# A change to a kernel

A Trainium2 kernel in Tile. Each change is traced through the code before it is run; then its result is given, and at the end why.

## The inputs

From the reference program:

~~~python
D_MODEL = 1024
BATCH = 1
SEQ = 1024
DEPTH = 1
CHUNK = 64
Q_BLOCK = 128
HEAD_DIM = 64
FOX_HEADS = 8
SB_HEADS = 8
FOX_WIDTH = FOX_HEADS * HEAD_DIM
SB_WIDTH = SB_HEADS * HEAD_DIM
MIX_WIDTH = FOX_WIDTH + SB_WIDTH
IN_SPLITS = (FOX_WIDTH, FOX_WIDTH, FOX_WIDTH, FOX_WIDTH, FOX_HEADS,
             SB_WIDTH, SB_WIDTH, SB_WIDTH, SB_WIDTH)
IN_WIDTH = 4 * FOX_WIDTH + FOX_HEADS + 4 * SB_WIDTH
DEEPNORM_ALPHA = (2.0 * DEPTH) ** 0.25
DEEPNORM_BETA = (8.0 * DEPTH) ** -0.25
LN_EPS = 1e-5
kernel_name = "hybrid_fox_stickbreaking_deepnorm_adaln"
_drawn_inputs = setup_inputs
def setup_inputs(seed: int = 0) -> dict:
    key = jax.random.key(seed)
    ks = jax.random.split(key, 16)
    x = jax.random.normal(ks[0], (BATCH, SEQ, D_MODEL), jnp.float32)
    c = jax.random.normal(ks[1], (BATCH, D_MODEL), jnp.float32)
    w_ada = jax.random.normal(ks[2], (DEPTH, D_MODEL, 3 * D_MODEL), jnp.float32) * (0.5 * D_MODEL ** -0.5)
    b_ada = 0.02 * jax.random.normal(ks[3], (DEPTH, 3 * D_MODEL), jnp.float32)
    col_scale = []
    for idx, w in enumerate(IN_SPLITS):
        is_value = idx in (2, 6)
        col_scale.append(jnp.full((w,), DEEPNORM_BETA if is_value else 1.0, jnp.float32))
    col_scale = jnp.concatenate(col_scale)
    w_in = jax.random.normal(ks[4], (DEPTH, D_MODEL, IN_WIDTH), jnp.float32) * (D_MODEL ** -0.5) * col_scale
    b_f = 2.0 + 0.5 * jax.random.normal(ks[5], (DEPTH, FOX_HEADS), jnp.float32)
    w_out = jax.random.normal(ks[6], (DEPTH, MIX_WIDTH, D_MODEL), jnp.float32) * (MIX_WIDTH ** -0.5) * DEEPNORM_BETA
    ln_g = 1.0 + 0.02 * jax.random.normal(ks[7], (DEPTH, D_MODEL), jnp.float32)
    ln_b = 0.02 * jax.random.normal(ks[8], (DEPTH, D_MODEL), jnp.float32)
    return {"x": x, "c": c, "w_ada": w_ada, "b_ada": b_ada, "w_in": w_in, "b_f": b_f,
            "w_out": w_out, "ln_g": ln_g, "ln_b": ln_b}
def setup_inputs(seed=0):
    import zlib
    import numpy as np
    out = dict(_drawn_inputs(seed))
    spreads = {}
    factors = {'b_ada': 8.0, 'b_f': 64.0, 'ln_g': 8.19, 'ln_b': 8.56}
    for name, (base, spread) in spreads.items():
        noise = np.random.default_rng([zlib.crc32(name.encode()), seed]).standard_normal(out[name].shape)
        drawn = base * np.exp(spread * noise) if base else spread * noise
        out[name] = __import__('jax').numpy.asarray(drawn.astype(out[name].dtype))
    for name, factor in factors.items():
        out[name] = (out[name] * factor).astype(out[name].dtype)
    return out
~~~

## The kernel

This version passes the check below.

~~~python
from contextlib import ExitStack
import concourse.bass as bass
import concourse.tile as tile
from concourse import mybir
from concourse.masks import make_identity
from concourse._compat import with_exitstack
F32 = mybir.dt.float32
F32R = mybir.dt.float32r
AF = mybir.ActivationFunctionType
ALU = mybir.AluOpType
P = 128
SEQ = 1024
D = 1024
NB = 8
NPAIR = 8
HD = 64
EPS = 1e-5
ALPHA = 2.0 ** 0.25
SCALE = HD ** -0.5
MASKED = -1.0e30
BIG = 3.0e38
@with_exitstack
def tile_hybrid_layer(
    ctx: ExitStack,
    tc: tile.TileContext,
    x: bass.AP,
    c_t: bass.AP,
    b_ss: bass.AP,
    b_gate: bass.AP,
    w_ss: bass.AP,
    w_gate: bass.AP,
    w_qkg: bass.AP,
    w_v0: bass.AP,
    w_v: bass.AP,
    b_f: bass.AP,
    w_out: bass.AP,
    ln_g: bass.AP,
    ln_b: bass.AP,
    out: bass.AP,
):
    nc = tc.nc
    cp = ctx.enter_context(tc.tile_pool(name="const", bufs=1))
    sb = ctx.enter_context(tc.tile_pool(name="sb", bufs=1))
    ps = ctx.enter_context(tc.tile_pool(name="ps", bufs=1, space=bass.MemoryType.PSUM))
    dr = ctx.enter_context(tc.tile_pool(name="dr", bufs=1, space=bass.MemoryType.DRAM))
    def big(tag, bufs, name, dt=F32, shape=None):
        return sb.tile(shape or [P, 1024], dt, tag=tag, bufs=bufs, name=name)
    def att_tile(name, dt=F32):
        return big("att", 5, name, dt)
    def pt_tile(which, name, dt=F32R, shape=None):
        return big("pth" if which == 0 else "ptl", 3, name, dt, shape)
    def acc_tile(name):
        return ps.tile([P, 512], F32, tag="acc", bufs=2, name=name)
    def t_tile(name):
        return ps.tile([P, 512], F32, tag="T", bufs=2, name=name)
    def s_tile(name):
        return ps.tile([P, 2, 512], F32, tag="S", bufs=2, name=name)
    ident = cp.tile([P, P], F32, tag="ident", name="ident")
    make_identity(nc, ident)
    tri = cp.tile([P, P], F32, tag="tri", name="tri")
    nc.gpsimd.memset(tri, 1.0)
    nc.gpsimd.affine_select(out=tri, in_=tri, pattern=[[1, P]], base=0,
                            channel_multiplier=-1, compare_op=ALU.is_ge, fill=0.0)
    ones = cp.tile([P, P], F32, tag="ones", name="ones")
    nc.gpsimd.memset(ones, 1.0)
    mhalf = cp.tile([P, 1], F32, tag="mhalf", name="mhalf")
    nc.gpsimd.memset(mhalf, -0.5)
    y_dr = dr.tile([NPAIR, P, SEQ], F32, tag="y_dr", name="y_dr")
    f_dr = dr.tile([8, SEQ], F32, tag="f_dr", name="f_dr")
    def load_w(key, src, n):
        r = sb.tile([P, 528], F32, tag="wraw", bufs=2, name=f"wr_{key}")
        nc.sync.dma_start(r[:, :n], src)
        return r
    def split_w(key, r, n):
        hi = sb.tile([P, 528], F32R, tag="whi", bufs=5, name=f"wh_{key}")
        lo = sb.tile([P, 528], F32R, tag="wlo", bufs=5, name=f"wl_{key}")
        nc.gpsimd.tensor_scalar(hi[:, :n], r[:, :n], 1.0, 1.0, op0=ALU.mult, op1=ALU.mult)
        nc.gpsimd.tensor_tensor(lo[:, :n], r[:, :n], hi.bitcast(F32)[:, :n], op=ALU.subtract)
        return hi, lo
    def fetch_half(p, m, h):
        r = load_w(f"{p}_{m}_{h}", w_qkg[p, m, h], 512)
        return split_w(f"{p}_{m}_{h}", r, 512)
    def fetch_m(p, m):
        return [fetch_half(p, m, h) for h in range(2)]
    wss_sb = []
    def load_ss(kb):
        t = sb.tile([P, NB, 256], F32, tag="v", bufs=3, name=f"wss_{kb}")
        nc.sync.dma_start(t, w_ss[kb])
        wss_sb.append(t)
    c_sb = cp.tile([P, NB], F32, tag="c_sb", name="c_sb")
    nc.sync.dma_start(c_sb, c_t)
    load_ss(0)
    xt = []
    def load_x(t):
        xi = att_tile(f"x_{t}") if t < 5 else pt_tile(0, f"x_{t}", F32)
        nc.sync.dma_start(xi, x[t * P:(t + 1) * P, :])
        xt.append(xi)
    for t in range(4):
        load_x(t)
    bss_sb = cp.tile([P, NB, 2], F32, tag="bss", name="bss_sb")
    nc.sync.dma_start(bss_sb, b_ss)
    M0 = (2, 0, 1)
    tiles0 = {m: [fetch_half(0, m, 0)] for m in M0[:2]}
    for t in range(4, NB):
        load_x(t)
    tiles0[1] = [fetch_half(0, 1, 0)]
    load_ss(1)
    load_ss(2)
    bf_sb = cp.tile([P, 8], F32, tag="bf", name="bf_sb")
    nc.sync.dma_start(bf_sb, b_f.to_broadcast([P, 8]))
    cm = cp.tile([P, NB], F32, tag="cm", name="cm")
    sc = cp.tile([P, NB], F32, tag="sc", name="sc")
    nc.scalar.activation(cm, c_sb, AF.Tanh, scale=0.5)
    nc.vector.scalar_tensor_tensor(sc, cm, 1.0, c_sb, op0=ALU.add, op1=ALU.mult)
    nc.vector.tensor_scalar(sc, sc, 0.5, None, op0=ALU.mult)
    def ln_stats(src, name):
        st = sb.tile([P, 2, 6], F32, tag="st", bufs=3, name=f"st_{name}")
        nc.vector.bn_stats(st[:, 0, :], src[:, 0:512])
        nc.vector.bn_stats(st[:, 1, :], src[:, 512:1024])
        mv = sb.tile([P, 2], F32, tag="mv", bufs=3, name=f"mv_{name}")
        nc.vector.bn_aggr(mv, st)
        rs = sb.tile([P, 2], F32, tag="rs", bufs=3, name=f"rs_{name}")
        nc.vector.tensor_scalar_add(rs[:, 0:1], mv[:, 1:2], EPS)
        nc.gpsimd.tensor_tensor(rs[:, 0:1], rs[:, 0:1], mhalf, op=ALU.pow)
        return mv, rs
    u_hi = [big(f"u{kb}", 1, f"uh_{kb}", F32R) for kb in range(NB)]
    u_lo = [big(f"v{kb}", 1, f"ul_{kb}", F32R) for kb in range(NB)]
    modc = cp.tile([P, NB, 2], F32, tag="modc", name="modc")
    def norm_x(t):
        mv, rs = ln_stats(xt[t], f"a{t}")
        nc.gpsimd.tensor_scalar(rs[:, 1:2], mv[:, 0:1], rs[:, 0:1], -1.0, op0=ALU.mult, op1=ALU.mult)
        nc.scalar.activation(xt[t], xt[t], AF.Identity, scale=rs[:, 0:1], bias=rs[:, 1:2])
    def mod_columns(kb):
        w = wss_sb[kb]
        mp = t_tile(f"mp_{kb}")
        if kb == 0:
            for s in range(2):
                for kt in range(NB):
                    nc.tensor.matmul(mp[:, s:s + 1], w[:, kt, s * P:(s + 1) * P], sc[:, kt:kt + 1],
                                     start=(kt == 0), stop=(kt == NB - 1))
        else:
            acc = sb.tile([P, 256], F32, tag="tm", bufs=2, name=f"macc_{kb}")
            nc.vector.tensor_scalar(acc, w[:, 0, :], sc[:, 0:1], None, op0=ALU.mult)
            for kt in range(1, NB):
                nc.vector.scalar_tensor_tensor(acc, w[:, kt, :], sc[:, kt:kt + 1], acc,
                                               op0=ALU.mult, op1=ALU.add)
            for s in range(2):
                nc.tensor.matmul(mp[:, s:s + 1], acc[:, s * P:(s + 1) * P], ones[:, 0:1],
                                 start=True, stop=True)
        nc.vector.tensor_tensor(modc[:, kb, :], mp[:, 0:2], bss_sb[:, kb, :], op=ALU.add)
        nc.vector.tensor_scalar_add(modc[:, kb, 0:1], modc[:, kb, 0:1], 1.0)
    u32 = {}
    def u_half(kb, h):
        if h == 0:
            u32[kb] = big("k", 3, f"u32_{kb}")
        s = slice(h * 512, h * 512 + 512)
        tp = t_tile(f"xT_{kb}_{h}")
        for j in range(4):
            nc.tensor.transpose(tp[:, j * P:(j + 1) * P], xt[4 * h + j][:, kb * P:(kb + 1) * P], ident)
        nc.scalar.activation(u32[kb][:, s], tp, AF.Identity,
                             scale=modc[:, kb, 0:1], bias=modc[:, kb, 1:2])
        nc.scalar.copy(u_hi[kb][:, s], u32[kb][:, s])
        eng = nc.vector if h == 0 or kb < 2 else nc.gpsimd
        eng.tensor_tensor(u_lo[kb][:, s], u32[kb][:, s], u_hi[kb].bitcast(F32)[:, s], op=ALU.subtract)
    def evac_q(p, ch, acc, qst):
        s = slice(ch * 512, ch * 512 + 512)
        for h in range(2):
            r = slice(h * HD, h * HD + HD)
            o = slice((1 - h) * HD, (1 - h) * HD + HD)
            nc.scalar.activation(qst[h][r, s], acc[r, :], AF.Copy, scale=SCALE)
            nc.vector.scalar_tensor_tensor(qst[h][o, s], acc[r, :], SCALE, qst[h].bitcast(F32)[r, s],
                                           op0=ALU.mult, op1=ALU.subtract)
    def evac_k(p, ch, acc, kst, klo):
        s = slice(ch * 512, ch * 512 + 512)
        for h in range(2):
            r = slice(h * HD, h * HD + HD)
            o = slice((1 - h) * HD, (1 - h) * HD + HD)
            nc.scalar.copy(kst[h][r, s], acc[r, :])
            kf = kst[h].bitcast(F32)
            nc.sync.dma_start(kf[o, s], kf[r, s])
            nc.vector.tensor_tensor(klo[r, s], acc[r, :], kf[r, s], op=ALU.subtract)
    def evac_g(p, ch, acc, sg):
        s = slice(ch * 512, ch * 512 + 512)
        e = sb.tile([P, 512], F32, tag="ge", bufs=1, name=f"ge_{p}_{ch}")
        nc.scalar.activation(e, acc, AF.Tanh, scale=0.5)
        nc.vector.scalar_tensor_tensor(sg[:, s], e, 1.0, acc, op0=ALU.add, op1=ALU.mult)
    def m_step(acc, tiles, kt, ch):
        hi, lo = tiles[kt // 4]
        c = slice((kt % 4) * P, (kt % 4) * P + P)
        s = slice(ch * 512, ch * 512 + 512)
        nc.tensor.matmul(acc, hi[:, c], u_hi[kt][:, s], start=(kt == 0), stop=False)
        nc.tensor.matmul(acc, hi[:, c], u_lo[kt][:, s], start=False, stop=False)
        nc.tensor.matmul(acc, lo[:, c], u_hi[kt][:, s], start=False, stop=(kt == NB - 1))
    qst, kst, klo, sgt, vt = {}, {}, {}, {}, {}
    def make_q(p):
        qst[p] = [big("q", 3, f"q_{p}_{h}", F32R) for h in range(2)]
    def make_k(p):
        kst[p] = [big("k", 3, f"k_{p}_{h}", F32R) for h in range(2)]
        klo[p] = big("kl", 2, f"kl_{p}", F32R)
    def make_g(p):
        sgt[p] = big("sg", 2, f"sg_{p}")
    def evac_m(p, m, ch, acc):
        if m == 0:
            evac_q(p, ch, acc, qst[p])
        elif m == 1:
            evac_k(p, ch, acc, kst[p], klo[p])
        else:
            evac_g(p, ch, acc, sgt[p])
    def gen_m(p, m):
        tiles = fetch_m(p, m)
        yield
        (make_q, make_k, make_g)[m](p)
        for ch in range(2):
            acc = acc_tile(f"m_{p}_{m}_{ch}")
            for kt in range(NB):
                m_step(acc, tiles, kt, ch)
                if kt == NB - 1:
                    evac_m(p, m, ch, acc)
                if kt % 2 == 1:
                    yield
    fsb = cp.tile([P, NB, 8], F32, tag="fsb", name="fsb")
    def gen_v(g):
        n = 264 if g == 0 else 256
        quarters = []
        for h in range(4):
            src = w_v0[h] if g == 0 else w_v[g - 1, h]
            quarters.append(split_w(f"v{g}_{h}", load_w(f"v{g}_{h}", src, 2 * n), 2 * n))
        yield
        for p in (2 * g, 2 * g + 1):
            vt[p] = sb.tile([P, NB, 256], F32R, tag="v", bufs=3, name=f"v_{p}")
        for t in range(NB):
            acc = acc_tile(f"v_{g}_{t}")
            ts_ = slice(t * P, (t + 1) * P)
            for kt in range(NB):
                hi, lo = quarters[kt // 2]
                s = slice((kt % 2) * n, (kt % 2) * n + n)
                nc.tensor.matmul(acc[:, :n], u_hi[kt][:, ts_], hi[:, s], start=(kt == 0), stop=False)
                nc.tensor.matmul(acc[:, :n], u_lo[kt][:, ts_], hi[:, s], start=False, stop=False)
                nc.tensor.matmul(acc[:, :n], u_hi[kt][:, ts_], lo[:, s], start=False, stop=(kt == NB - 1))
                if kt == 3:
                    yield
            for i in range(2):
                v4 = vt[2 * g + i].rearrange("p t (x c) -> p t x c", c=HD)
                a4 = acc[:, i * P:(i + 1) * P].rearrange("p (x c) -> p x c", c=HD)
                nc.scalar.copy(v4[:, t, 0::3, :], a4)
                nc.vector.tensor_tensor(v4[:, t, 1:3, :], a4, v4.bitcast(F32)[:, t, 0::3, :],
                                        op=ALU.subtract)
            if g == 0:
                nc.vector.tensor_tensor(fsb[:, t, :], acc[:, 256:264], bf_sb, op=ALU.add)
            yield
    def forget_logs():
        ff = fsb.rearrange("p t h -> p (t h)")
        ab = cp.tile([P, 64], F32, tag="fab", name="fab")
        lf = cp.tile([P, NB, 8], F32, tag="flf", name="flf")
        l2 = lf.rearrange("p t h -> p (t h)")
        pre = cp.tile([P, NB, 8], F32, tag="fpre", name="fpre")
        nc.vector.scalar_tensor_tensor(ab, ff, -1.0, ff, op0=ALU.mult, op1=ALU.max)
        nc.scalar.activation(ab, ab, AF.Exp, scale=-1.0)
        nc.scalar.activation(ab, ab, AF.Ln, bias=1.0)
        nc.vector.scalar_tensor_tensor(l2, ff, 0.0, ab, op0=ALU.min, op1=ALU.subtract)
        nc.vector.memset(pre[:, 0, :], 0.0)
        for t in range(1, NB):
            nc.vector.tensor_tensor(pre[:, t, :], pre[:, t - 1, :], lf[:, t - 1, :], op=ALU.add)
        return lf, pre
    def forget_rows(lf, pre):
        fp = s_tile("fcum")
        for t in range(NB):
            o = fp[:8, t // 4, (t % 4) * P:(t % 4) * P + P]
            nc.tensor.matmul(o, lf[:, t, :], tri, start=True, stop=False)
            nc.tensor.matmul(o, pre[:, t, :], ones, start=False, stop=True)
        fr = att_tile("frow")[:8, :]
        nc.scalar.activation(fr.rearrange("p (a b) -> p a b", a=2), fp[:8], AF.Copy, scale=-1.0)
        nc.sync.dma_start(f_dr, fr)
    fb = {}
    def load_fb(hh):
        fb[hh] = att_tile(f"fb_{hh}")
        nc.sync.dma_start(fb[hh], f_dr[hh:hh + 1, :].to_broadcast([P, SEQ]))
    st_w, st_pt = {}, {}
    def att_scores(u):
        p, h, i = u
        ke = (i + 1) * P
        ns = 1 if ke <= 512 else 2
        w = ke // ns
        r = slice(h * HD, h * HD + HD)
        qs = slice(i * P, i * P + P)
        dg = slice(ke - P, ke)
        if p < 4:
            f = fb[2 * p + h]
            nc.gpsimd.affine_select(out=f[:, dg], in_=f[:, dg], pattern=[[-1, P]], base=0,
                                    channel_multiplier=1, compare_op=ALU.is_ge, fill=MASKED)
        S = s_tile(f"S_{p}_{h}_{i}")
        for s in range(ns):
            ks = slice(s * w, s * w + w)
            nc.tensor.matmul(S[:, s, :w], qst[p][h][:, qs], kst[p][h][:, ks], start=True, stop=False)
            nc.tensor.matmul(S[:, s, :w], qst[p][h][r, qs], klo[p][r, ks], start=False, stop=True)
        v3 = lambda a: a[:, :ke].rearrange("p (a b) -> p a b", a=ns)
        if p < 4:
            a = att_tile(f"a_{p}_{h}_{i}")
            nm = sb.tile([P, 1], F32, tag="nm", bufs=4, name=f"nm_{p}_{h}_{i}")
            l = sb.tile([P, 1], F32, tag="l", bufs=4, name=f"l_{p}_{h}_{i}")
            nc.vector.tensor_tensor_reduce(out=v3(a), in0=S[:, :ns, :w], in1=v3(f),
                                           op0=ALU.add, op1=ALU.min, scale=-1.0, scalar=BIG,
                                           accum_out=nm)
            nc.scalar.activation(a[:, :ke], a[:, :ke], AF.Exp, scale=-1.0, bias=nm, accum_out=l)
            nc.vector.reciprocal(l, l)
            nc.gpsimd.tensor_scalar(a[:, :ke], a[:, :ke], l, 1.0, op0=ALU.mult, op1=ALU.mult)
            st_w[u] = a
        else:
            kp = att_tile(f"kp_{p}_{h}_{i}")
            be = att_tile(f"be_{p}_{h}_{i}")
            nc.scalar.activation(v3(kp), S[:, :ns, :w], AF.Sigmoid, scale=-1.0)
            nc.scalar.activation(v3(be), S[:, :ns, :w], AF.Sigmoid)
            for a, fill in ((kp, 1.0), (be, 0.0)):
                nc.gpsimd.affine_select(out=a[:, dg], in_=a[:, dg], pattern=[[-1, P]], base=-1,
                                        channel_multiplier=1, compare_op=ALU.is_ge, fill=fill)
            rv = kp[:, :ke][:, ::-1]
            nc.vector.tensor_tensor_scan(rv, rv, rv, initial=1.0, op0=ALU.mult, op1=ALU.min)
            nc.gpsimd.tensor_tensor(be[:, :ke - 1], be[:, :ke - 1], kp[:, 1:ke], op=ALU.mult)
            st_w[u] = be
    def att_transpose(u):
        p, h, i = u
        a = st_w.pop(u)
        j, qo = i // 2, (i % 2) * P
        for g in range((i // 4) + 1):
            n = min(4, i + 1 - 4 * g)
            if (p, h, j, g) not in st_pt:
                st_pt[p, h, j, g] = [pt_tile(x, f"pt{x}_{p}_{h}_{j}_{g}", F32R, [P, 4, 256])
                                     for x in range(2)]
            hi, lo = st_pt[p, h, j, g]
            tp = t_tile(f"T_{p}_{h}_{i}_{g}")
            for b in range(n):
                kb = 4 * g + b
                nc.tensor.transpose(tp[:, b * P:(b + 1) * P], a[:, kb * P:(kb + 1) * P], ident)
            t3 = tp[:, :n * P].rearrange("p (a b) -> p a b", a=n)
            nc.scalar.copy(hi[:, :n, qo:qo + P], t3)
            nc.vector.tensor_tensor(lo[:, :n, qo:qo + P], t3, hi.bitcast(F32)[:, :n, qo:qo + P],
                                    op=ALU.subtract)
    y_last = {}
    def att_pv(p, h, j):
        acc = acc_tile(f"pv_{p}_{h}_{j}")
        last = 2 * j + 1
        for kb in range(last + 1):
            hi, lo = st_pt[p, h, j, kb // 4]
            q0 = P if kb == last else 0
            lhs = vt[p][:, kb, h * P:(h + 1) * P]
            nc.tensor.matmul(acc[:, q0:256], lhs, hi[:, kb % 4, q0:], start=(kb == 0), stop=False)
            nc.tensor.matmul(acc[:, q0:256], lhs, lo[:, kb % 4, q0:], start=False, stop=(kb == last))
        r = slice(h * HD, h * HD + HD)
        o = slice((1 - h) * HD, (1 - h) * HD + HD)
        qs = slice(j * 256, j * 256 + 256)
        tm = sb.tile([P, 256], F32, tag="tm", bufs=2, name=f"tm_{p}_{h}_{j}")
        yt = sb.tile([P, 256], F32, tag="yt", bufs=2, name=f"yt_{p}_{h}_{j}")
        nc.scalar.copy(tm[r, :], acc[o, :256])
        nc.vector.tensor_tensor(yt[r, :], acc[r, :256], tm[r, :], op=ALU.add)
        nc.vector.scalar_tensor_tensor(yt[r, :], yt[r, :], 0.5, sgt[p][r, qs], op0=ALU.mult, op1=ALU.mult)
        nc.sync.dma_start(y_dr[p, r, qs], yt[r, :])
    def attention(units, fillers, n_fill, lag=2):
        done = [0]
        total = len(units) * 2
        def fill(step):
            want = n_fill * step // total
            while done[0] < want:
                done[0] += 1
                if next(fillers, "end") == "end":
                    return
        seen = set()
        for k in range(len(units) + lag):
            if k < len(units):
                att_scores(units[k])
            fill(2 * k + 1)
            if k >= lag:
                u = units[k - lag]
                att_transpose(u)
                fill(2 * k + 2)
                seen.add(u)
                if (u[0], u[1], u[2] ^ 1) in seen:
                    att_pv(u[0], u[1], u[2] // 2)
            else:
                fill(2 * k + 2)
        for _ in fillers:
            pass
    def chain(gens):
        for g in gens:
            yield from g
    stile = [s_tile(f"st_{m}") for m in range(2)]
    accs = {m: [stile[m][:, 0, :], stile[m][:, 1, :]] for m in range(2)}
    accs[2] = [acc_tile(f"st_2_{ch}") for ch in range(2)]
    mod_columns(0)
    for t in range(4):
        norm_x(t)
    u_half(0, 0)
    for m in M0:
        m_step(accs[m][0], tiles0[m], 0, 0)
    for t in range(4, NB):
        norm_x(t)
    u_half(0, 1)
    for m in M0:
        m_step(accs[m][1], tiles0[m], 0, 1)
    for m in M0:
        tiles0[m].append(fetch_half(0, m, 1))
    for kb in range(1, NB):
        mod_columns(kb)
        if kb + 2 < NB:
            load_ss(kb + 2)
        for h in range(2):
            u_half(kb, h)
        for m in M0:
            for ch in range(2):
                m_step(accs[m][ch], tiles0[m], kb, ch)
    make_g(0)
    make_q(0)
    make_k(0)
    for m in M0:
        for ch in range(2):
            evac_m(0, m, ch, accs[m][ch])
    for _ in gen_v(0):
        pass
    logs = forget_logs()
    for k, _ in enumerate(gen_m(1, 2)):
        if k == 4:
            forget_rows(*logs)
            load_fb(0)
            load_fb(1)
    gbc = {}
    def gen_gate():
        gbc[0] = att_tile("gate")
        nc.sync.dma_start(gbc[0], b_gate.to_broadcast([P, D]))
        yield
        for h in range(2):
            s = slice(h * 512, h * 512 + 512)
            ga = sb.tile([P, 512], F32, tag="ge", bufs=1, name=f"ga_{h}")
            for kt in range(NB):
                r = load_w(f"g{kt}_{h}", w_gate[kt, :, s], 512)
                if kt == 0:
                    nc.vector.tensor_scalar(ga, r[:, :512], sc[:, 0:1], None, op0=ALU.mult)
                else:
                    nc.vector.scalar_tensor_tensor(ga, r[:, :512], sc[:, kt:kt + 1], ga,
                                                   op0=ALU.mult, op1=ALU.add)
                yield
            gp = t_tile(f"gate_{h}")
            nc.tensor.matmul(gp, ones, ga, start=True, stop=True)
            nc.vector.tensor_tensor(gbc[0][:, s], gp, gbc[0][:, s], op=ALU.add)
            yield
    for p in range(NPAIR - 1):
        gens, n = [], 0
        if p % 2 == 1:
            gens.append(gen_v(p // 2 + 1))
            n += 17
        if 0 < p < NPAIR - 2:
            gens.append(gen_m(p + 1, 2))
            n += 9
        gens.append(gen_m(p + 1, 0))
        gens.append(gen_m(p + 1, 1))
        n += 18
        if p == 4:
            gens.append(gen_gate())
            n += 20
        units = [(p, h, i) for h in range(2) for i in reversed(range(NB))]
        attention(units, chain(gens), n)
        if p + 1 < 4:
            load_fb(2 * p + 2)
            load_fb(2 * p + 3)
    wo = []
    def load_wo():
        for pr in range(NPAIR):
            tag, bufs = (("q", 3), ("k", 3), ("kl", 2), ("v", 3))[pr % 4]
            r = big(tag, bufs, f"wor_{pr}")
            nc.sync.dma_start(r, w_out[pr * P:(pr + 1) * P, :])
            hi = big(f"u{pr}", 1, f"woh_{pr}", F32R)
            lo = big(f"v{pr}", 1, f"wol_{pr}", F32R)
            nc.gpsimd.tensor_scalar(hi, r, 1.0, 1.0, op0=ALU.mult, op1=ALU.mult)
            nc.vector.tensor_tensor(lo, r, hi.bitcast(F32), op=ALU.subtract)
            wo.append((hi, lo))
    p = NPAIR - 1
    units = [(p, h, i + d) for i in range(0, NB, 2) for h in range(2) for d in range(2)]
    attention(units, gen_m(p, 2), 20)
    load_wo()
    lgb = sb.tile([P, 2, 1024], F32, tag="v", bufs=3, name="lngb")
    nc.sync.dma_start(lgb[:, 0, :], ln_g.to_broadcast([P, D]))
    nc.sync.dma_start(lgb[:, 1, :], ln_b.to_broadcast([P, D]))
    gate = gbc[0]
    for t in range(NB):
        ts_ = slice(t * P, (t + 1) * P)
        y32 = sb.tile([P, NPAIR, P], F32, tag="q", bufs=3, name=f"y32_{t}")
        nc.sync.dma_start(y32, y_dr[:, :, ts_].rearrange("a p q -> p a q"))
        yh = pt_tile(0, f"yh_{t}", F32R, [P, NPAIR, P])
        yl = pt_tile(1, f"yl_{t}", F32R, [P, NPAIR, P])
        nc.gpsimd.tensor_scalar(yh, y32, 1.0, 1.0, op0=ALU.mult, op1=ALU.mult)
        nc.vector.tensor_tensor(yl, y32, yh.bitcast(F32), op=ALU.subtract)
        xr = big("k", 3, f"xr_{t}")
        nc.sync.dma_start(xr, x[ts_, :])
        r = att_tile(f"r_{t}")
        for h in range(2):
            s = slice(h * 512, h * 512 + 512)
            acc = acc_tile(f"o_{t}_{h}")
            for pr in range(NPAIR):
                hi, lo = wo[pr]
                nc.tensor.matmul(acc, yh[:, pr, :], hi[:, s], start=(pr == 0), stop=False)
                nc.tensor.matmul(acc, yl[:, pr, :], hi[:, s], start=False, stop=False)
                nc.tensor.matmul(acc, yh[:, pr, :], lo[:, s], start=False, stop=(pr == NPAIR - 1))
            nc.vector.tensor_tensor(r[:, s], acc, gate[:, s], op=ALU.mult)
            nc.vector.scalar_tensor_tensor(r[:, s], xr[:, s], ALPHA, r[:, s], op0=ALU.mult, op1=ALU.add)
        mv, rs = ln_stats(r, f"b{t}")
        for h in range(2):
            s = slice(h * 512, h * 512 + 512)
            nc.vector.scalar_tensor_tensor(r[:, s], r[:, s], mv[:, 0:1], lgb[:, 0, s],
                                           op0=ALU.subtract, op1=ALU.mult)
            nc.vector.scalar_tensor_tensor(r[:, s], r[:, s], rs[:, 0:1], lgb[:, 1, s],
                                           op0=ALU.mult, op1=ALU.add)
            nc.sync.dma_start(out[ts_, s], r[:, s])
_OUTS = [((1024, 1024), 'float32')]
def _layout(i):
    import numpy as np
    w_ada, b_ada, w_in, w_out = (np.asarray(i[k])[0] for k in ('w_ada', 'b_ada', 'w_in', 'w_out'))
    a = {}
    a['x'] = np.asarray(i['x'])[0]
    a['c_t'] = np.asarray(i['c']).reshape(8, 128).T
    a['b_ss'] = np.stack([b_ada[1024:2048].reshape(8, 128), b_ada[:1024].reshape(8, 128)], 2).transpose(1, 0, 2)
    a['b_gate'] = b_ada[None, 2048:]
    ss = np.stack([w_ada[:, 1024:2048], w_ada[:, :1024]], 0).reshape(2, 8, 128, 8, 128)
    a['w_ss'] = ss.transpose(3, 2, 1, 0, 4).reshape(8, 128, 8, 256)
    a['w_gate'] = w_ada[:, 2048:].reshape(8, 128, 1024)
    base = {'q': (0, 2056), 'k': (512, 2568), 'v': (1024, 3080), 'g': (1536, 3592)}
    def cols(n, p):
        o = base[n][p // 4] + (p % 4) * 128
        return w_in[:, o:o + 128]
    m = np.stack([np.stack([cols(n, p) for n in 'qkg'], 0) for p in range(8)], 0)
    a['w_qkg'] = m.reshape(8, 3, 2, 4, 128, 128).transpose(0, 1, 2, 4, 3, 5).reshape(8, 3, 2, 128, 512)
    def quarter(w):
        n = w.shape[1]
        return w.reshape(4, 2, 128, n).transpose(0, 2, 1, 3).reshape(4, 128, 2 * n)
    v = [np.concatenate([cols('v', 2 * g), cols('v', 2 * g + 1)], 1) for g in range(4)]
    a['w_v0'] = quarter(np.concatenate([v[0], w_in[:, 2048:2056]], 1))
    a['w_v'] = np.stack([quarter(w) for w in v[1:]], 0)
    a['b_f'] = np.asarray(i['b_f'])
    a['w_out'] = w_out
    a['ln_g'] = np.asarray(i['ln_g'])
    a['ln_b'] = np.asarray(i['ln_b'])
    return a
def kernel(**inputs):
    import numpy as _np
    import concourse.bacc as _bacc
    import concourse.tile as _tile
    from concourse import mybir as _mybir
    from concourse.bass_utils import run_bass_kernel_spmd as _run
    nc = _bacc.Bacc("TRN2", target_bir_lowering=False, num_devices=1)
    arrays, args = {}, []
    for name, v in _layout(inputs).items():
        a = _np.ascontiguousarray(v)
        arrays[f"in_{name}_dram"] = a
        args.append(nc.dram_tensor(f"in_{name}_dram", a.shape, _mybir.dt.from_np(a.dtype), kind="ExternalInput").ap())
    for i, (shape, dtype) in enumerate(_OUTS):
        dt = _mybir.dt.from_np(_np.dtype(dtype))
        args.append(nc.dram_tensor(f"out_{i}_dram", shape, dt, kind="ExternalOutput").ap())
    with _tile.TileContext(nc) as tc:
        tile_hybrid_layer(tc, *args)
    r = _run(nc, [arrays], core_ids=[0])
    return r.results[0]["out_0_dram"].reshape(1, 1024, 1024)
~~~

## The check

Each version is built for the chip and then run in the instruction-level simulator with its race detector on. The run must end, and the outputs must be finite and agree with the reference within bounds. A version can fail by a data race, a semaphore race, a deadlock, NaN or inf, wrong values, a read of memory that it has not written, or a refusal by the build. The simulator fills memory that was never written with NaN and refuses most reads of bytes that still belong to an earlier tile. Tile gives a tile its slot at its first write; tiles of one tag take their slots in the order in which the code first writes them, while other ready work may be reordered; a deadlock over slots is found when the kernel is built.

## Change 1, to the kernel above

~~~diff
--- before.py
+++ after.py
@@ -30,7 +30,7 @@
     w_ss: bass.AP,
     w_gate: bass.AP,
     w_qkg: bass.AP,
-    w_v0: bass.AP,
+    w_vf: bass.AP,
     w_v: bass.AP,
     b_f: bass.AP,
     w_out: bass.AP,
@@ -99,15 +99,9 @@
         load_x(t)
     bss_sb = cp.tile([P, NB, 2], F32, tag="bss", name="bss_sb")
     nc.sync.dma_start(bss_sb, b_ss)
-    M0 = (2, 0, 1)
-    tiles0 = {m: [fetch_half(0, m, 0)] for m in M0[:2]}
+    load_ss(1)
     for t in range(4, NB):
         load_x(t)
-    tiles0[1] = [fetch_half(0, 1, 0)]
-    load_ss(1)
-    load_ss(2)
-    bf_sb = cp.tile([P, 8], F32, tag="bf", name="bf_sb")
-    nc.sync.dma_start(bf_sb, b_f.to_broadcast([P, 8]))
     cm = cp.tile([P, NB], F32, tag="cm", name="cm")
     sc = cp.tile([P, NB], F32, tag="sc", name="sc")
     nc.scalar.activation(cm, c_sb, AF.Tanh, scale=0.5)
@@ -128,25 +122,29 @@
     modc = cp.tile([P, NB, 2], F32, tag="modc", name="modc")
     def norm_x(t):
         mv, rs = ln_stats(xt[t], f"a{t}")
-        nc.gpsimd.tensor_scalar(rs[:, 1:2], mv[:, 0:1], rs[:, 0:1], -1.0, op0=ALU.mult, op1=ALU.mult)
+        nc.vector.tensor_scalar(rs[:, 1:2], mv[:, 0:1], rs[:, 0:1], -1.0, op0=ALU.mult, op1=ALU.mult)
         nc.scalar.activation(xt[t], xt[t], AF.Identity, scale=rs[:, 0:1], bias=rs[:, 1:2])
     def mod_columns(kb):
         w = wss_sb[kb]
         mp = t_tile(f"mp_{kb}")
-        if kb == 0:
+        if kb < 2:
             for s in range(2):
                 for kt in range(NB):
                     nc.tensor.matmul(mp[:, s:s + 1], w[:, kt, s * P:(s + 1) * P], sc[:, kt:kt + 1],
                                      start=(kt == 0), stop=(kt == NB - 1))
         else:
-            acc = sb.tile([P, 256], F32, tag="tm", bufs=2, name=f"macc_{kb}")
-            nc.vector.tensor_scalar(acc, w[:, 0, :], sc[:, 0:1], None, op0=ALU.mult)
-            for kt in range(1, NB):
-                nc.vector.scalar_tensor_tensor(acc, w[:, kt, :], sc[:, kt:kt + 1], acc,
-                                               op0=ALU.mult, op1=ALU.add)
+            parts = [sb.tile([P, 256], F32, tag=g, bufs=2, name=f"macc_{g}_{kb}") for g in ("tm", "yt")]
+            for kt in range(NB):
+                acc = parts[kt % 2]
+                if kt < 2:
+                    nc.vector.tensor_scalar(acc, w[:, kt, :], sc[:, kt:kt + 1], None, op0=ALU.mult)
+                else:
+                    nc.vector.scalar_tensor_tensor(acc, w[:, kt, :], sc[:, kt:kt + 1], acc,
+                                                   op0=ALU.mult, op1=ALU.add)
             for s in range(2):
-                nc.tensor.matmul(mp[:, s:s + 1], acc[:, s * P:(s + 1) * P], ones[:, 0:1],
-                                 start=True, stop=True)
+                for i, acc in enumerate(parts):
+                    nc.tensor.matmul(mp[:, s:s + 1], acc[:, s * P:(s + 1) * P], ones[:, 0:1],
+                                     start=(i == 0), stop=(i == 1))
         nc.vector.tensor_tensor(modc[:, kb, :], mp[:, 0:2], bss_sb[:, kb, :], op=ALU.add)
         nc.vector.tensor_scalar_add(modc[:, kb, 0:1], modc[:, kb, 0:1], 1.0)
     u32 = {}
@@ -160,7 +158,7 @@
         nc.scalar.activation(u32[kb][:, s], tp, AF.Identity,
                              scale=modc[:, kb, 0:1], bias=modc[:, kb, 1:2])
         nc.scalar.copy(u_hi[kb][:, s], u32[kb][:, s])
-        eng = nc.vector if h == 0 or kb < 2 else nc.gpsimd
+        eng = nc.vector if h == 0 else nc.gpsimd
         eng.tensor_tensor(u_lo[kb][:, s], u32[kb][:, s], u_hi[kb].bitcast(F32)[:, s], op=ALU.subtract)
     def evac_q(p, ch, acc, qst):
         s = slice(ch * 512, ch * 512 + 512)
@@ -181,9 +179,8 @@
             nc.vector.tensor_tensor(klo[r, s], acc[r, :], kf[r, s], op=ALU.subtract)
     def evac_g(p, ch, acc, sg):
         s = slice(ch * 512, ch * 512 + 512)
-        e = sb.tile([P, 512], F32, tag="ge", bufs=1, name=f"ge_{p}_{ch}")
-        nc.scalar.activation(e, acc, AF.Tanh, scale=0.5)
-        nc.vector.scalar_tensor_tensor(sg[:, s], e, 1.0, acc, op0=ALU.add, op1=ALU.mult)
+        nc.scalar.activation(sg[:, s], acc, AF.Tanh, scale=0.5)
+        nc.vector.scalar_tensor_tensor(sg[:, s], sg[:, s], 1.0, acc, op0=ALU.add, op1=ALU.mult)
     def m_step(acc, tiles, kt, ch):
         hi, lo = tiles[kt // 4]
         c = slice((kt % 4) * P, (kt % 4) * P + P)
@@ -210,7 +207,7 @@
         tiles = fetch_m(p, m)
         yield
         (make_q, make_k, make_g)[m](p)
-        for ch in range(2):
+        for ch in ((1, 0) if m == 2 and p >= 4 else (0, 1)):
             acc = acc_tile(f"m_{p}_{m}_{ch}")
             for kt in range(NB):
                 m_step(acc, tiles, kt, ch)
@@ -220,10 +217,10 @@
                     yield
     fsb = cp.tile([P, NB, 8], F32, tag="fsb", name="fsb")
     def gen_v(g):
-        n = 264 if g == 0 else 256
+        n = 264 if g == 2 else 256
         quarters = []
         for h in range(4):
-            src = w_v0[h] if g == 0 else w_v[g - 1, h]
+            src = w_vf[h] if g == 2 else w_v[g - (g > 2), h]
             quarters.append(split_w(f"v{g}_{h}", load_w(f"v{g}_{h}", src, 2 * n), 2 * n))
         yield
         for p in (2 * g, 2 * g + 1):
@@ -245,7 +242,7 @@
                 nc.scalar.copy(v4[:, t, 0::3, :], a4)
                 nc.vector.tensor_tensor(v4[:, t, 1:3, :], a4, v4.bitcast(F32)[:, t, 0::3, :],
                                         op=ALU.subtract)
-            if g == 0:
+            if g == 2:
                 nc.vector.tensor_tensor(fsb[:, t, :], acc[:, 256:264], bf_sb, op=ALU.add)
             yield
     def forget_logs():
@@ -284,8 +281,8 @@
         r = slice(h * HD, h * HD + HD)
         qs = slice(i * P, i * P + P)
         dg = slice(ke - P, ke)
-        if p < 4:
-            f = fb[2 * p + h]
+        if p >= 4:
+            f = fb[2 * (p - 4) + h]
             nc.gpsimd.affine_select(out=f[:, dg], in_=f[:, dg], pattern=[[-1, P]], base=0,
                                     channel_multiplier=1, compare_op=ALU.is_ge, fill=MASKED)
         S = s_tile(f"S_{p}_{h}_{i}")
@@ -294,7 +291,7 @@
             nc.tensor.matmul(S[:, s, :w], qst[p][h][:, qs], kst[p][h][:, ks], start=True, stop=False)
             nc.tensor.matmul(S[:, s, :w], qst[p][h][r, qs], klo[p][r, ks], start=False, stop=True)
         v3 = lambda a: a[:, :ke].rearrange("p (a b) -> p a b", a=ns)
-        if p < 4:
+        if p >= 4:
             a = att_tile(f"a_{p}_{h}_{i}")
             nm = sb.tile([P, 1], F32, tag="nm", bufs=4, name=f"nm_{p}_{h}_{i}")
             l = sb.tile([P, 1], F32, tag="l", bufs=4, name=f"l_{p}_{h}_{i}")
@@ -354,81 +351,63 @@
         nc.vector.tensor_tensor(yt[r, :], acc[r, :256], tm[r, :], op=ALU.add)
         nc.vector.scalar_tensor_tensor(yt[r, :], yt[r, :], 0.5, sgt[p][r, qs], op0=ALU.mult, op1=ALU.mult)
         nc.sync.dma_start(y_dr[p, r, qs], yt[r, :])
-    def attention(units, fillers, n_fill, lag=2):
-        done = [0]
-        total = len(units) * 2
-        def fill(step):
-            want = n_fill * step // total
-            while done[0] < want:
-                done[0] += 1
-                if next(fillers, "end") == "end":
-                    return
-        seen = set()
-        for k in range(len(units) + lag):
-            if k < len(units):
-                att_scores(units[k])
-            fill(2 * k + 1)
-            if k >= lag:
-                u = units[k - lag]
-                att_transpose(u)
-                fill(2 * k + 2)
-                seen.add(u)
-                if (u[0], u[1], u[2] ^ 1) in seen:
-                    att_pv(u[0], u[1], u[2] // 2)
-            else:
-                fill(2 * k + 2)
-        for _ in fillers:
-            pass
     def chain(gens):
         for g in gens:
             yield from g
+    M0 = (2, 0, 1)
     stile = [s_tile(f"st_{m}") for m in range(2)]
     accs = {m: [stile[m][:, 0, :], stile[m][:, 1, :]] for m in range(2)}
     accs[2] = [acc_tile(f"st_2_{ch}") for ch in range(2)]
-    mod_columns(0)
     for t in range(4):
         norm_x(t)
+    mod_columns(0)
+    tiles0 = {m: [fetch_half(0, m, 0)] for m in M0}
     u_half(0, 0)
+    mod_columns(1)
+    u_half(1, 0)
     for m in M0:
         m_step(accs[m][0], tiles0[m], 0, 0)
     for t in range(4, NB):
         norm_x(t)
     u_half(0, 1)
+    u_half(1, 1)
+    load_ss(2)
     for m in M0:
-        m_step(accs[m][1], tiles0[m], 0, 1)
+        m_step(accs[m][0], tiles0[m], 1, 0)
     for m in M0:
         tiles0[m].append(fetch_half(0, m, 1))
-    for kb in range(1, NB):
-        mod_columns(kb)
-        if kb + 2 < NB:
-            load_ss(kb + 2)
-        for h in range(2):
-            u_half(kb, h)
-        for m in M0:
-            for ch in range(2):
+    for m in M0:
+        for kb in range(2):
+            m_step(accs[m][1], tiles0[m], kb, 1)
+    for kb in range(3, NB):
+        load_ss(kb)
+    mod_columns(2)
+    for h in range(2):
+        u_half(2, h)
+    for kb in range(2, NB):
+        if kb + 1 < NB:
+            mod_columns(kb + 1)
+            for h in range(2):
+                u_half(kb + 1, h)
+        for ch in range(2):
+            for m in M0:
                 m_step(accs[m][ch], tiles0[m], kb, ch)
+    bf_sb = cp.tile([P, 8], F32, tag="bf", name="bf_sb")
+    nc.sync.dma_start(bf_sb, b_f.to_broadcast([P, 8]))
     make_g(0)
     make_q(0)
     make_k(0)
     for m in M0:
         for ch in range(2):
             evac_m(0, m, ch, accs[m][ch])
-    for _ in gen_v(0):
-        pass
-    logs = forget_logs()
-    for k, _ in enumerate(gen_m(1, 2)):
-        if k == 4:
-            forget_rows(*logs)
-            load_fb(0)
-            load_fb(1)
     gbc = {}
     def gen_gate():
-        gbc[0] = att_tile("gate")
+        gt = sb.tile([P, 2, D], F32, tag="v", bufs=3, name="gate")
+        gbc[0] = gt[:, 1, :]
         nc.sync.dma_start(gbc[0], b_gate.to_broadcast([P, D]))
-        yield
         for h in range(2):
             s = slice(h * 512, h * 512 + 512)
-            ga = sb.tile([P, 512], F32, tag="ge", bufs=1, name=f"ga_{h}")
+            ga = gt[:, 0, s]
             for kt in range(NB):
                 r = load_w(f"g{kt}_{h}", w_gate[kt, :, s], 512)
                 if kt == 0:
@@ -436,56 +415,85 @@
                 else:
                     nc.vector.scalar_tensor_tensor(ga, r[:, :512], sc[:, kt:kt + 1], ga,
                                                    op0=ALU.mult, op1=ALU.add)
-                yield
             gp = t_tile(f"gate_{h}")
             nc.tensor.matmul(gp, ones, ga, start=True, stop=True)
             nc.vector.tensor_tensor(gbc[0][:, s], gp, gbc[0][:, s], op=ALU.add)
-            yield
-    for p in range(NPAIR - 1):
-        gens, n = [], 0
-        if p % 2 == 1:
-            gens.append(gen_v(p // 2 + 1))
-            n += 17
-        if 0 < p < NPAIR - 2:
-            gens.append(gen_m(p + 1, 2))
-            n += 9
-        gens.append(gen_m(p + 1, 0))
-        gens.append(gen_m(p + 1, 1))
-        n += 18
-        if p == 4:
-            gens.append(gen_gate())
-            n += 20
-        units = [(p, h, i) for h in range(2) for i in reversed(range(NB))]
-        attention(units, chain(gens), n)
-        if p + 1 < 4:
-            load_fb(2 * p + 2)
-            load_fb(2 * p + 3)
+        yield
+    def gen_forget():
+        forget_rows(*forget_logs())
+        load_fb(0)
+        load_fb(1)
+        yield
     wo = []
     def load_wo():
         for pr in range(NPAIR):
-            tag, bufs = (("q", 3), ("k", 3), ("kl", 2), ("v", 3))[pr % 4]
+            tag, bufs = (("q", 3), ("k", 3), ("kl", 2), ("sg", 2))[pr % 4]
             r = big(tag, bufs, f"wor_{pr}")
             nc.sync.dma_start(r, w_out[pr * P:(pr + 1) * P, :])
             hi = big(f"u{pr}", 1, f"woh_{pr}", F32R)
             lo = big(f"v{pr}", 1, f"wol_{pr}", F32R)
-            nc.gpsimd.tensor_scalar(hi, r, 1.0, 1.0, op0=ALU.mult, op1=ALU.mult)
-            nc.vector.tensor_tensor(lo, r, hi.bitcast(F32), op=ALU.subtract)
+            nc.scalar.copy(hi, r)
+            eng = nc.vector if pr % 2 == 0 else nc.gpsimd
+            eng.tensor_tensor(lo, r, hi.bitcast(F32), op=ALU.subtract)
             wo.append((hi, lo))
-    p = NPAIR - 1
-    units = [(p, h, i + d) for i in range(0, NB, 2) for h in range(2) for d in range(2)]
-    attention(units, gen_m(p, 2), 20)
-    load_wo()
+    slots = [
+        ([gen_v(0), gen_m(1, 0), gen_m(1, 1)], 35),
+        ([gen_m(1, 2), gen_v(1), gen_m(2, 0), gen_m(2, 1)], 44),
+        ([gen_m(2, 2), gen_m(3, 0), gen_m(3, 1)], 27),
+        ([gen_m(3, 2), gen_v(2), gen_forget(), gen_m(4, 0), gen_m(4, 1)], 45),
+        ([gen_m(4, 2), gen_m(5, 0), gen_m(5, 1)], 27),
+        ([gen_m(5, 2), gen_v(3), gen_m(6, 0), gen_m(6, 1)], 44),
+        ([gen_m(6, 2), gen_gate(), gen_m(7, 0), gen_m(7, 1)], 28),
+        ([gen_m(7, 2)], 9),
+    ]
+    LEAD = 3
+    LAG = 2
+    fillers = chain([g for gens, _ in slots for g in gens])
+    done = [0]
+    def fill(step):
+        step += LEAD
+        p = min(step // 32, NPAIR)
+        want = sum(n for _, n in slots[:p])
+        if p < NPAIR:
+            want += slots[p][1] * (step % 32) // 32
+        while done[0] < want:
+            done[0] += 1
+            next(fillers, None)
+    def order(p):
+        if p < 4:
+            return [(p, h, i) for h in range(2) for i in range(NB)]
+        if p < NPAIR - 1:
+            return [(p, h, i) for h in range(2) for i in reversed(range(NB))]
+        return [(p, h, i + d) for i in reversed(range(0, NB, 2)) for h in range(2) for d in (1, 0)]
+    units = [u for p in range(NPAIR) for u in order(p)]
+    seen = set()
+    for k in range(len(units) + LAG):
+        if k < len(units):
+            att_scores(units[k])
+            p, h, i = units[k]
+            if 4 <= p < NPAIR - 1 and i == 0:
+                load_fb(2 * (p - 4) + h + 2)
+        fill(2 * k + 1)
+        if k >= LAG:
+            u = units[k - LAG]
+            att_transpose(u)
+            seen.add(u)
+            fill(2 * k + 2)
+            if (u[0], u[1], u[2] ^ 1) in seen:
+                att_pv(u[0], u[1], u[2] // 2)
+        if k == 16 * (NPAIR - 1) + 4:
+            load_wo()
     lgb = sb.tile([P, 2, 1024], F32, tag="v", bufs=3, name="lngb")
     nc.sync.dma_start(lgb[:, 0, :], ln_g.to_broadcast([P, D]))
     nc.sync.dma_start(lgb[:, 1, :], ln_b.to_broadcast([P, D]))
     gate = gbc[0]
-    for t in range(NB):
+    for t in (6, 7, 4, 5, 2, 3, 0, 1):
         ts_ = slice(t * P, (t + 1) * P)
         y32 = sb.tile([P, NPAIR, P], F32, tag="q", bufs=3, name=f"y32_{t}")
         nc.sync.dma_start(y32, y_dr[:, :, ts_].rearrange("a p q -> p a q"))
         yh = pt_tile(0, f"yh_{t}", F32R, [P, NPAIR, P])
         yl = pt_tile(1, f"yl_{t}", F32R, [P, NPAIR, P])
-        nc.gpsimd.tensor_scalar(yh, y32, 1.0, 1.0, op0=ALU.mult, op1=ALU.mult)
+        nc.scalar.copy(yh, y32)
         nc.vector.tensor_tensor(yl, y32, yh.bitcast(F32), op=ALU.subtract)
         xr = big("k", 3, f"xr_{t}")
         nc.sync.dma_start(xr, x[ts_, :])
@@ -520,7 +528,7 @@
     ss = np.stack([w_ada[:, 1024:2048], w_ada[:, :1024]], 0).reshape(2, 8, 128, 8, 128)
     a['w_ss'] = ss.transpose(3, 2, 1, 0, 4).reshape(8, 128, 8, 256)
     a['w_gate'] = w_ada[:, 2048:].reshape(8, 128, 1024)
-    base = {'q': (0, 2056), 'k': (512, 2568), 'v': (1024, 3080), 'g': (1536, 3592)}
+    base = {'q': (2056, 0), 'k': (2568, 512), 'v': (3080, 1024), 'g': (3592, 1536)}
     def cols(n, p):
         o = base[n][p // 4] + (p % 4) * 128
         return w_in[:, o:o + 128]
@@ -530,10 +538,10 @@
         n = w.shape[1]
         return w.reshape(4, 2, 128, n).transpose(0, 2, 1, 3).reshape(4, 128, 2 * n)
     v = [np.concatenate([cols('v', 2 * g), cols('v', 2 * g + 1)], 1) for g in range(4)]
-    a['w_v0'] = quarter(np.concatenate([v[0], w_in[:, 2048:2056]], 1))
-    a['w_v'] = np.stack([quarter(w) for w in v[1:]], 0)
+    a['w_vf'] = quarter(np.concatenate([v[2], w_in[:, 2048:2056]], 1))
+    a['w_v'] = np.stack([quarter(v[g]) for g in (0, 1, 3)], 0)
     a['b_f'] = np.asarray(i['b_f'])
-    a['w_out'] = w_out
+    a['w_out'] = np.concatenate([w_out[512:], w_out[:512]], 0)
     a['ln_g'] = np.asarray(i['ln_g'])
     a['ln_b'] = np.asarray(i['ln_b'])
     return a
@@ -552,7 +560,7 @@
     for i, (shape, dtype) in enumerate(_OUTS):
         dt = _mybir.dt.from_np(_np.dtype(dtype))
         args.append(nc.dram_tensor(f"out_{i}_dram", shape, dt, kind="ExternalOutput").ap())
-    with _tile.TileContext(nc) as tc:
+    with _tile.TileContext(nc, schedule_with_timeline_sim=True) as tc:
         tile_hybrid_layer(tc, *args)
     r = _run(nc, [arrays], core_ids=[0])
     return r.results[0]["out_0_dram"].reshape(1, 1024, 1024)
~~~

### Trace

1. Hunks in order.
- `w_v0` becomes `w_vf`. Early fetches move, `load_ss(1)` comes earlier, and the `bf_sb` load comes later.
- `norm_x` uses the Vector engine. `mod_columns` takes the PE path for kb < 2, else two partial sums in tags "tm" and "yt".
- `evac_g` works in place in `sg`; tag "ge" goes. `gen_m` runs ch (1, 0) for m == 2 and p >= 4.
- `gen_v` carries forget columns at g == 2. The fox branch becomes p >= 4.
- `attention` is replaced by one pipeline over all units, with `slots`, `LEAD = 3`, `LAG = 2`.
- The gate moves to tag "v". `load_wo` uses "sg" instead of "v" and is emitted inside the loop at k == 116.
- Output tiles run 6, 7, 4, 5, 2, 3, 0, 1. `_layout` swaps halves, and the context gets `schedule_with_timeline_sim=True`.

2. Layout. `base` now gives p 0..3 the stick-breaking columns and p 4..7 the fox columns. `w_vf` is v[2] plus columns 2048:2056, 264 wide, matching `n = 264 if g == 2`. `w_v[g - (g > 2)]` gives 0, 1, 2 for g = 0, 1, 3, matching `(0, 1, 3)`. `w_out` is rotated by 512 rows to match. All consistent.

3. Start. `mp[:, s:s+1]` groups for s = 0 and s = 1 share a bank, but each finishes before the next begins. The Trainium skill's PSUM page says a first matmul clears bits and not data, so column 0 survives. Each partial has its first write at kt = 0 or 1, and two matmuls sum them. Closed.

4. Tag "v", 3 slots, during the start. wss_3 and wss_4 need wss_0 and wss_1, whose readers are already emitted. wss_5 waits for `mod_columns(2)`, which needs no later sync DMA. The six half-fetches against 5 "whi" slots wait for a first-half tile, last read at kb = 3; steps kb 2 and 3 need only first halves. No cycle there.

5. Filler counts. `gen_m` yields 1 + 2*4 = 9, `gen_v` 1 + 8*2 = 17, forget and gate 1 each. The slots give 35, 44, 27, 45, 27, 44, 28, 9, all equal to the constants.

6. p = 0: does `att_pv` outrun v_0? `att_pv(0,0,0)` comes at k = 3 after `fill(8)`: step 11, 35*11//32 = 12 yields, so t = 0..4 are written and kb 0, 1 are needed. At k = 5, step 15 gives 16 yields, t = 0..6, and kb up to 3 is needed. At k = 7 it is all done. Fine.

7. Handover to p = 1: before `att_scores(units[16])`, `fill(32)` is step 35, want = 35 + 44*3//32 = 39, so q_1 and k_1 are evacuated. The last `att_pv` of p = 0 is at k = 17 with want = 35 + 44*7//32 = 44. `gen_v(1)` allocates v_3 at yield 46, after v_0's last read is emitted. Holds.

8. Tag "att", 5 slots, in p = 3. `gen_forget` is the 27th yield of slot 3: 45*20//32 = 28, at k = 56. fb_0 and fb_1 then hold two slots, leaving three for be_{k-2}, be_{k-1} and kp_k. be_k waits for the transposes of unit k-2, which need no "att" slot and can be scheduled as ready work. Tight, but without a cycle. In p >= 4, `load_fb` follows the last read of the fb it displaces, and i runs downward, so masking the diagonal block spoils nothing read later.

9. When is `sgt[p]` first read against its write? `att_pv` reads `sgt[p][r, qs]`. For p >= 4 the order starts with i = 7, 6, so j = 3 reads columns 768:1024, written by ch = 1, which is now first. That needs 5 yields of `gen_m(p, 2)`: one fetch, then four for kt = 1, 3, 5, 7, with `evac_m` just before the fifth.
- p = 4: k = 67, `fill(136)`, step 139, 27*11//32 = 9. Enough.
- p = 5: 44*11//32 = 15. Enough.
- p = 6: 28*11//32 = 9. Enough.
- p = 7: units 112 and 113 are (7,0,7) and (7,0,6). Unit 113 is transposed at k = 115. `fill(232)` is step 235, p = 7, and 9*11//32 = 3.

10. With three yields, `gen_m(7, 2)` has fetched, called `make_g(7)`, and emitted m_steps kt 0..3 of ch = 1. No `evac_g` exists yet. Then `att_pv(7, 0, 3)` emits `nc.vector.scalar_tensor_tensor(yt[r, :], yt[r, :], 0.5, sgt[p][r, qs], ...)`. `sgt[7]` is a declared tile with no writer, so the name resolves but the bytes do not. Nothing orders that read after the write, because in program order the write comes later. `att_pv(7, 1, 3)` at k = 117 has 9*15//32 = 4 yields and meets the same. Yield 5 needs 9*s//32 >= 5, so s = 18, at `fill(239)`, k = 119.

11. Could some earlier call bring the fillers further ahead? The final drain loop `for _ in fillers` of the old `attention` is gone, and the old p = 7 call used n = 20: at k = 3, 20*8//32 = 5 yields, exactly the write needed. The new 9 takes that lead away, and `LEAD = 3` does not replace it.

12. Does `load_wo` at k = 116 add trouble? wor_3 and wor_7 are first written in tag "sg" (2 slots) before sg_7's first write at k = 119. If sg_7 gets its slot only then, it needs wor_3 or wor_7 released. Their copies write woh_3 and woh_7, which need uh_3 and uh_7 released by the ch = 0 matmuls of `gen_m(7, 2)`. The ch = 0 accumulator needs one of two "acc" slots: m_7_2_1 holds one until `evac_g` writes sg_7, and the PV chain ahead of it reads sg_7 as well. That can close a slot cycle, a second consequence of the same shortage. It lies behind the unwritten read in program order.

13. Remaining places. y_dr is read after all its writes are emitted, and tag "v" for gate and lngb has room after v_4 and v_5 retire. `nc.scalar.copy(yh, y32)` is a legal SBUF copy.

14. Weighing. The read of `sgt[7]` columns 768:1024 before any write follows from fixed Python counts and occurs on every schedule. The slot cycle over "sg" is the next candidate, should the build reach it first. The forecast is a failure as a read of a tile that has not been written.

Verdict before the run: it reads memory that it has not written, or goes out of bounds (chance of passing: 4 in 100).

### Result

The version read memory that it had not written, or went out of bounds.

~~~text
RuntimeError: Attempt to read data for sbuf tensor sg_7_7056 (id: 930) accessed memory that's potentially conflicting with
  - wor_3_7190 (line 47, id: 956)
~~~

## Trying a fix

Steps 9 to 12 found it: `sg_7_7056` is `sgt[7]`, read before its write, and `wor_3_7190` (line 47) is the early tenant of "sg". A repair needs 5 yields at k = 115 and 9 before `load_wo` at k = 116. A budget of 23 supplies both.

~~~diff
--- before.py
+++ after.py
@@ -445,5 +445,5 @@
         ([gen_m(5, 2), gen_v(3), gen_m(6, 0), gen_m(6, 1)], 44),
         ([gen_m(6, 2), gen_gate(), gen_m(7, 0), gen_m(7, 1)], 28),
-        ([gen_m(7, 2)], 9),
+        ([gen_m(7, 2)], 23),
     ]
     LEAD = 3
~~~

At k = 115, 23*11//32 = 7 yields, so `evac_g` of ch = 1 precedes its readers. At k = 116, 23*13//32 = 9, so every `u` read and sg_7 write precedes `load_wo`. Calls after the chain ends return None. wor_3 then needs only sg_6 released. The denser "acc" use near k = 111 to 116 and a value fault hidden so far remain the risks, both smaller than the fault closed. Chance of passing: 86 in 100.

The patched version passed the check.

The run confirms that a budget of 23 removes the early read and that no slot deadlock follows; it was not run on a chip. The patch cures the fault. It gives up the even spread: the filler ends at k = 116. "9 before `load_wo`" is more than the order in "sg" needs, since five advances already put sg_7's first write ahead of wor_3; nine also put the ch = 0 reads of the `u` tiles ahead of the weight tiles that reuse their slots. Fewer than nine was not run. `LEAD` is another place that could supply the advances (not run).

## Why change 1 failed

The deciding rule is Tile's: it orders a read only behind writes already emitted, and the Python counts in the code decide what has been emitted. A read that precedes its producer in program order carries no dependency on that producer. Before the change, the old `attention` call for the last pair had a budget of 20, so the gate was written in time, and the old `load_wo` used "v" instead of "sg", so no weight tile entered "sg". A chip would be harmed too (not run): the multiply would take bytes that are not this gate, giving wrong y rows.

The trace in hindsight. The forecast was right, by the right cause. Steps 9 and 10 decided it: three advances against five needed; recounted, both hold, as does k = 119. Step 11 rightly names the old protection, 20*8//32 = 5.

Step 13 is false where it says "has room after v_4 and v_5 retire". v_6, v_7 and the gate then fill all three slots, so lngb also needs v_6 retired, which the end of pair 6 gives.

Step 12 foresaw wor_3 ahead of sg_7, and the message confirms that pair. Its cycle was a guess: the early PV read has no emitted writer to wait for, and no deadlock was reported. The patched version writes sg_7 before `load_wo`, so that order is gone.

To carry over. When filler generators are re-budgeted across a software pipeline, recount for each slot, the last one included, how many advances are granted before the first consumer and how many the producing write needs. Check also that no other tile of that tag is first written in between.
